# A change to a kernel

A Trainium2 kernel in raw Bass. Each change is traced through the code before it is run; then its result is given, and at the end why.

## The inputs

From the reference program:

~~~python
D_MODEL = 1024
BATCH = 1
SEQ = 256
DEPTH = 1
RET_HEADS = 4
RET_V_DIM = D_MODEL // 2 // RET_HEADS
RET_QK_DIM = RET_V_DIM // 2
RET_CHUNK = 128
ATT_HEAD_DIM = 64
ATT_HEADS = D_MODEL // 2 // ATT_HEAD_DIM
DILATED_CONFIGS = ((128, 1), (512, 4), (2048, 16))
N_EXPERTS = 16
EC_CAPACITY_FACTOR = 2
D_FF_EXPERT = 2048
RET_QK_W = RET_HEADS * RET_QK_DIM
RET_V_W = RET_HEADS * RET_V_DIM
ATT_W = ATT_HEADS * ATT_HEAD_DIM
MIX_WIDTH = RET_V_W + ATT_W
IN_PROJ_WIDTH = 2 * RET_QK_W + 2 * RET_V_W + 3 * ATT_W
RMS_EPS = 1e-6
GN_EPS = 1e-5
MASK_VALUE = -1e30
DEPTH_2 = 2
P_DIM = 256
D_FF = 2816
ML_HEADS = 4
ML_QK_DIM = 64
ML_V_DIM = 128
ML_CHUNK = 64
SW_Q_HEADS = 8
SW_KV_HEADS = 2
SW_HEAD_DIM = 64
WINDOW = 128
REL_BUCKETS = 32
REL_MAX_DIST = 128
EPS = 1e-6
ML_QK_W = ML_HEADS * ML_QK_DIM
ML_V_W = ML_HEADS * ML_V_DIM
SW_Q_W = SW_Q_HEADS * SW_HEAD_DIM
SW_KV_W = SW_KV_HEADS * SW_HEAD_DIM
_drawn_inputs = setup_inputs
def setup_inputs(seed=0):
    out = dict(first_inputs(seed))
    for name, value in second_inputs(seed + 1).items():
        if name != "x":
            out[name + "_2"] = value
    return out
def setup_inputs(seed=0):
    import zlib
    import numpy as np
    out = dict(_drawn_inputs(seed))
    spreads = {}
    factors = {'g_pre_mix': 3.146,
     'g_post_ffn': 8.0,
     'b_igate_2': 200.0,
     'ml_out_norm_2': 3.366,
     'q_norm_2': 8.0,
     'k_norm_2': 8.0,
     'sinks_2': 198.662,
     'ple_norm_2': 52.507,
     'rel_bias_2': 2.764,
     'ffn2_norm_2': 3.596}
    for name, (base, spread) in spreads.items():
        noise = np.random.default_rng([zlib.crc32(name.encode()), seed]).standard_normal(out[name].shape)
        drawn = base * np.exp(spread * noise) if base else spread * noise
        out[name] = __import__('jax').numpy.asarray(drawn.astype(out[name].dtype))
    for name, factor in factors.items():
        out[name] = (out[name] * factor).astype(out[name].dtype)
    return out
~~~

## The kernel

This version passes the check below. Parts that the changes do not touch are left out, as marked.

~~~python
import numpy as np
import concourse.bass as bass
from concourse import mybir
from contextlib import ExitStack
F32 = mybir.dt.float32
ROUNDED = mybir.dt.float32r
ALU = mybir.AluOpType
ACT = mybir.ActivationFunctionType
AX = mybir.AxisListType
P = 128
D = 1024
TOK = 256
NT = TOK // P
KT = D // P
# ... lines 15 to 25 left out
HALF = D // 2
# ... lines 27 to 30 left out
IN_PIECES = [("ak", 2048), ("aq", 1536), ("av", 2560), ("rqk", 0), ("rv", 512), ("rg", 1024)]
ADA_AFTER = {("rqk", 1): 4, ("rv", 0): 2, ("rv", 1): 6, ("rg", 1): 4}
# ... lines 33 to 42 left out
FIRST_UNIT = {name: 4 * i for i, (name, _) in enumerate(IN_PIECES)}
FIRST_UNIT["out"] = 4 * len(IN_PIECES)
FIRST_UNITS = FIRST_UNIT["out"] + KT
FIRST_SLOT = [POS_IN[name, half] for name, _ in IN_PIECES for half in range(2)] + list(range(POS_WOUT, POS_LAYER))
# ... lines 47 to 124 left out
class InOrder:
    def __init__(self, engine, program):
        self.engine, self.program, self.open = engine, program, False
    def settle(self):
        if self.open:
            self.engine.drain()
            self.open = False
    def wait_ge(self, signal, value):
        self.settle()
        self.program.wait_ge(signal, value)
# ... lines 135 to 143 left out
def build(nc, a, const, skew, mod_rows, out):
    ctx = ExitStack()
    with ctx:
        S = Signals(nc, ctx)
# ... lines 148 to 184 left out
        PS = ctx.enter_context(nc.psum_tensor("PS", [P, 8, 512], F32))
# ... lines 186 to 240 left out
        b_late = Region(5 * D).take(2, 512)
# ... lines 242 to 244 left out
        rg = first.take(NT, HALF)
# ... lines 246 to 253 left out
        rg_tanh = rg
# ... lines 255 to 333 left out
        def _(sp):
# ... lines 335 to 350 left out
            def small_fills(name):
# ... lines 352 to 359 left out
                elif name == "aq":
                    for g in range(4):
                        sp.dma_start(b_late[32 * g:32 * g + 32], a["b_ada"][0, ADA_WIDTH:3 * ADA_WIDTH].rearrange(
                            "(i g n) -> g i n", i=2, g=4)[g].partition_broadcast(32)).then_inc(S["late_full"], 16)
                    sp.dma_start(cst[:, P:NKEPT], const[:, P:NKEPT]).then_inc(S["const_full"], 16)
                elif name == "av":
                    for i, gain in enumerate(("g_post_mix", "g_pre_ffn", "g_post_ffn")):
# ... lines 367 to 372 left out
            for name, col in IN_PIECES:
                for half in range(2):
                    fill(POS_IN[name, half], w_in[:, 4 * half:4 * half + 4, col:col + 512])
                    for _ in range(ADA_AFTER.get((name, half), 0)):
# ... lines 377 to 402 left out
            def group_fills(q, peeled):
                for r in range(GROUP):
                    at = r * EXPERT_SLOTS
                    for part, w in enumerate(("w_gate_e", "w_up_e")):
# ... lines 407 to 420 left out
            for l in range(LAYERS):
# ... lines 422 to 458 left out
                for j, (col, width) in enumerate(Z_PIECES):
                    for half in range(2):
                        fill(POS_LAYER + OFF_Z + 2 * j + half, z[:, 4 * half:4 * half + 4, col:col + width],
# ... lines 462 to 476 left out
        def _(pool):
# ... lines 478 to 486 left out
            def inverse_root(need, turn, src, eps, signal):
                pool.wait_ge(S[need], turn)
                n = src.shape[1]
                nc.gpsimd.tensor_tensor(src, src, eps[:, 0:n], ALU.add)
                nc.gpsimd.drain()
# ... lines 492 to 497 left out
            for i in range(2):
                pool.wait_ge(S["ada_row"], 2 + i)
# ... lines 500 to 511 left out
            def scaled_root(name, scale, l):
                inverse_root("mean_squares", squares_turn(name, l), ms[:, :], eps_rms, "row_roots")
                nc.gpsimd.drain()
# ... lines 515 to 530 left out
        def _(program):
# ... lines 532 to 542 left out
            for i, name in enumerate(("ret_decay_fwd", "ret_decay_bwd")):
# ... lines 544 to 566 left out
            activation(lg_a, lg_a, ACT.Ln, bias=1.0).then_inc(S["lg_ln"], 1)
            first_hi(0)
            act.wait_ge(S["mod_cols"], 1)
            for k in range(KT):
                last = activation(hT[:, k, :], PS[:, k // 2, (k % 2) * TOK:(k % 2) * TOK + TOK], ACT.Identity,
                                  scale=scale_m[:, k:k + 1], bias=shift_m[:, k:k + 1])
                if k % 2 == 0:
                    last = activation(hT_split[:, 0, k, :], hT[:, k, :], ACT.Copy)
                last.then_inc(S["h_rows"], 1)
                if k % 2 == 1 and k < 6:
                    first_hi(k // 2 + 1)
            first_hi(4, 5)
            for h in range(RET_H):
                act.wait_ge(S["decay_arg"], h + 1)
                activation(decay[:, h, :], decay[:, h, :], ACT.Exp).then_inc(S["decay"], 1)
            first_hi(6, 7)
            act.wait_ge(S["piece_done"], 1)
            activation(akT.rearrange("p a n -> p (a n)"), two_banks(4), ACT.Copy).then_inc(S["cols_copied"], 1)
            act.wait_ge(S["rep"], 1)
            activation(rep, PS[0:SW_H, 6, 0:3 * P], ACT.Copy).then_inc(S["rep_copied"], 1)
            first_hi(*range(8, 16))
            def att_exp(h):
                act.wait_ge(S["att_scores"], h + 1)
                for t in range(NT):
                    last = activation(scores[:, h % 2, t * TOK:(t + 1) * TOK], scores[:, h % 2, t * TOK:(t + 1) * TOK],
                                        ACT.Exp, bias=att_stat[:, 0, h, t:t + 1],
                                        accum_out=att_stat[:, 1, h, t:t + 1])
                last.then_inc(S["att_p"], 1)
            def att_copy(h):
                act.wait_ge(S["att_t"], h + 1)
                if h >= 2:
                    act.wait_ge(S["att_av"], h - 1)
                activation(scores[:, 2 + h % 2, :], PS[:, 6, :], ACT.Copy).then_inc(S["att_pT"], 1)
            def gate_tanh(t):
                act.wait_ge(S["rg_done"], t + 1)
                activation(rg_tanh[:, t, :], PS[:, 4 + t, :], ACT.Tanh, scale=0.5).then_inc(S["rg_tanh"], 1)
            att_exp(0)
            att_exp(1)
            att_copy(0)
            att_copy(1)
            act.wait_ge(S["piece_done"], 4)
            activation(qkT.rearrange("p a n -> p (a n)"), two_banks(0), ACT.Copy).then_inc(S["cols_copied"], 1)
            att_exp(2)
            att_exp(3)
            for h in range(2, ATT_H, 2):
                att_copy(h)
                if h == 2:
                    first_hi(16, 17, 18, 19)
                elif h == 6:
                    gate_tanh(0)
                att_copy(h + 1)
                if h + 2 < ATT_H:
                    att_exp(h + 2)
                    att_exp(h + 3)
                if h == 4:
                    first_hi(20, 21, 22, 23)
            def y_hi(bank, k):
# ... lines 624 to 634 stand in the diff
            for t in range(NT):
                act.wait_ge(S["mixed"], t + 1)
                square_sum(two_banks(2 * t), t, ms_post, unread(t))
                if t == 1:
                    act.wait_ge(S["first_T"], 7)
                    activation(hT[:, :, 0:P], two_banks(4).rearrange("p (k n) -> p k n", k=KT), ACT.Copy).then_inc(
                        S["first_hT"], 1)
                act.wait_ge(S["x_mid"], t + 2)
                square_sum(x[:, t, :], t, ms, unread(t))
            activation(hn_split[:, 0, 0, :], hn[:, 0, :], ACT.Copy).then_inc(S["hn_hi"], 1)
            act.wait_ge(S["first_T"], 8)
            activation(hT[:, 0:4, P:TOK], PS[:, 6, :].rearrange("p (k n) -> p k n", k=4), ACT.Copy).then_inc(
                S["first_hT"], 1)
            activation(hn_split[:, 0, 1, :], hn[:, 1, :], ACT.Copy).then_inc(S["hn_hi"], 1)
            act.wait_ge(S["logits"], 1)
            act.wait_ge(S["logits_max"], 1)
            for t in range(NT):
                last = activation(aff[:, t, :], PS[:, 0, NE * t:NE * t + NE], ACT.Exp,
                                    bias=rt_stat[:, 0, t:t + 1], accum_out=rt_stat[:, 1, t:t + 1])
            last.then_inc(S["aff_exp"], 1)
            act.wait_ge(S["gathered"], 1)
            activation(group_rows[:, 0:512], PS[:, 6, :], ACT.Copy).then_inc(S["xeT"], 1)
            program.dma_start(p_("ffn1"), a["ffn1_norm_2"][0].rearrange("(p k) -> p k", k=KT)).then_inc(
                S["gain_full"], 16)
            def hidden_rows(q):
                for r in range(GROUP):
                    before = BIG + q * GROUP_SLOTS + r * EXPERT_SLOTS
                    act.wait_ge(S["big_used"], before + KT // 2)
                    activation(e_tanh, PS[:, 2, :], ACT.Tanh, scale=0.5).then_inc(S["e_tanh"], 1)
                    act.wait_ge(S["e_tr"], q * GROUP + r + 1)
                    activation(e_hT.rearrange("p s n -> p (s n)"), PS[:, 4, :], ACT.Copy).then_inc(S["e_hT"], 1)
                    if r == 0 and isinstance(q, int):
                        act.wait_ge(S["big_used"], before + KT + 1)
                        act.wait_ge(S["xe"], 1)
                        for half in range(2):
                            last = activation(xeT[:, 4 * half:4 * half + 4, 0:P],
                                              PS[:, 6 + half, :].rearrange("p (k n) -> p k n", k=4), ACT.Copy)
                        last.then_inc(S["xeT"], 1)
                    act.wait_ge(S["big_used"], before + EXPERT_SLOTS)
                    activation(Y_e, PS[:, 5, 0:TOK], ACT.Copy).then_inc(S["y_copied"], 1)
                    if r == 0 and isinstance(q, int):
                        for k in range(0, KT, 2):
                            act.wait_ge(S["gathered"], 5 + k + 1)
                            activation(xeT[:, k, P:NE * CAP], PS[:, LATE_BANK[k % 4], 0:NE * CAP - P],
                                       ACT.Copy).then_inc(S["xeT"], 1)
                        act.wait_ge(S["gathered"], 5 + KT)
            hidden_rows(0)
            for q in act.loop(NQ, 1):
                hidden_rows(q)
            for t, (signal, turn) in enumerate((("combined_first", 1), ("combined", 1))):
                act.wait_ge(S[signal], turn)
                square_sum(two_banks(6 * t), t, ms_post, arena[:, 6 * D:7 * D])
            def split_hi(u, weights, slot_pos, first_use, base, fills):
                if u >= UNIT_BUFFERS or base > FIRST_UNITS:
                    act.wait_ge(S["unit_used"], base + (u - UNIT_BUFFERS + 1))
                if first_use:
                    act.wait_ge(S[f"slot{slot_pos % R}_full"], fills + 16 * (slot_pos // R + 1))
# ... lines 692 to 872 left out
        def _(program):
# ... lines 874 to 891 left out
            def ada_row(chunk, bias):
                dve.wait_ge(S["ada_done"], chunk + 1)
                tt(ada_rows[chunk], PS[:, 7, :], bias, ALU.add).then_inc(S["ada_row"], 1)
            dve.wait_ge(S["pre_full"], 80)
            ada_row(0, b_rows)
# ... lines 897 to 903 left out
            def first_lo(*ns):
                for n in ns:
                    dve.wait_ge(S["unit_hi"], n + 1)
                    tt(unit(1, n), first_part(n), unit(0, n).bitcast(F32), ALU.subtract).then_inc(S["unit_split"], 1)
            for k in range(KT):
# ... lines 909 to 911 left out
                tt(hT_split[:, 1, k, :], hT[:, k, :], hT_split[:, 0, k, :].bitcast(F32), ALU.subtract).then_inc(
                    S["first_hT"], 1)
                if k % 2 == 0:
                    first_lo(k // 2)
            first_lo(4, 5)
# ... lines 917 to 924 left out
            first_lo(6, 7, 8, 9)
            for done, b, dst in ((2, 0, aqT), (3, 2, av)):
# ... lines 927 to 929 left out
                if done == 2:
                    first_lo(*range(10, 14))
# ... lines 932 to 935 left out
                dve.wait_ge(S["att_s"], h + 1)
                if h >= 2:
                    dve.wait_ge(S["att_t"], h - 1)
                s_h = scores[:, h % 2, :].rearrange("p (t n) -> p t n", t=NT)
                stt(s_h, PS[:, 4 + h % 2, :].rearrange("p (t n) -> p t n", t=NT), DH ** -0.5, att_bias,
                    ALU.mult, ALU.add)
                dve.run(V.tensor_reduce, att_stat[:, 0, h, :], s_h, AX.X, ALU.max, negate=True).then_inc(S["att_scores"], 1)
            def ret_weight(h):
                dve.wait_ge(S["ret_s"], h + 1)
                stt(decay[:, h, :], PS[:, h % 2, :], RET_DK ** -0.5, decay[:, h, :], ALU.mult,
                    ALU.mult).then_inc(S["ret_w"], 1)
            att_scores(0)
            att_scores(1)
            first_lo(14, 15)
            att_scores(2)
            att_scores(3)
            first_lo(16, 17, 18, 19)
            att_scores(4)
            att_scores(5)
            dve.wait_ge(S["late_full"], 112)
            dve.wait_ge(S["piece_done"], 5)
            dve.run(V.tensor_copy, rv.rearrange("p a n -> p (a n)"),
                    PS[:, 0:2, :].rearrange("p b n -> p (b n)")).then_inc(S["in_copied"], 1)
            ada_row(1, b_late[:, 0, :])
            att_scores(6)
            dve.wait_ge(S["decay"], RET_H)
            ret_weight(0)
            ret_weight(1)
            att_scores(7)
            dve.wait_ge(S["rep_copied"], 1)
            dve.run(V.tensor_copy, rep_kept, rep).then_inc(S["rep_copied"], 1)
            ret_weight(2)
            ret_weight(3)
            first_lo(20, 21, 22, 23)
            dve.wait_ge(S["ret_y"], 1)
            ret_out = PS[:, 0:2, :].rearrange("p t (h d) -> p t h d", h=RET_H)
            by_head = lambda v: v.rearrange("p (t h) -> p t h", t=NT)
            dve.run(V.reduce_sum, by_head(head_mean[:, :]), ret_out, AX.X)
            ts(head_mean[:, :], head_mean[:, :], -1.0 / RET_DV, None, ALU.mult)
            yc = heads(hn[:, :, 0:HALF], RET_H)
            tt(yc, ret_out, wide_of(by_head(head_mean[:, :]), RET_DV), ALU.add).then_inc(S["gn_read"], 1)
            stt(heads(hn[:, :, HALF:D], RET_H), yc, 1.0 / RET_DV, yc, ALU.mult, ALU.mult)
            dve.run(V.reduce_sum, by_head(head_ms[:, :]), heads(hn[:, :, HALF:D], RET_H), AX.X).then_inc(S["var_ret"], 1)
            dve.wait_ge(S["att_p"], ATT_H)
            dve.run(V.reciprocal, att_stat[:, 2, :, :], att_stat[:, 1, :, :])
            dve.wait_ge(S["att_av"], ATT_H)
            tt(heads(hn[:, :, HALF:D], ATT_H), heads(PS[:, 2:4, :], ATT_H),
               wide_of(att_stat[:, 2, :, :].rearrange("p h t -> p t h"), DH), ALU.mult).then_inc(S["y_rows"], 1)
            first_lo(24, 25)
            dve.wait_ge(S["head_roots"], 1)
            tt(yc, yc, wide_of(by_head(head_ms[:, :]), RET_DV), ALU.mult)
            def gated_y(t):
                dve.wait_ge(S["rg_tanh"], t + 1)
                stt(rg[:, t, :], rg_tanh[:, t, :], 1.0, PS[:, 4 + t, :], ALU.add, ALU.mult)
                stt(hn[:, t, 0:HALF], hn[:, t, 0:HALF], 0.5, rg[:, t, :], ALU.mult, ALU.mult).then_inc(S["y_rows"], 1)
            def y_lo(turn, bank, k):
                dve.wait_ge(S["h_rows"], KT + turn)
# ... lines 993 to 1005 stand in the diff
            dve.wait_ge(S["mod_full"], 32)
            tt(mod[:, 2, :], mod[:, 2, :], g_post, ALU.mult)
            stt(mod[:, 4, :], mod[:, 4, :], 1.0, g_pre_f, ALU.add, ALU.mult)
            tt(mod[:, 5, :], mod[:, 5, :], g_post_f, ALU.mult).then_inc(S["x_mid"], 1)
            for t in range(NT):
                dve.wait_ge(S["mean_squares"], norm_turn(f"post{t}"))
                tt(hn[:, t, :], PS[:, 2 * t:2 * t + 2, :].rearrange("p b n -> p (b n)"), mod[:, 2, :], ALU.mult)
                dve.wait_ge(S["row_roots"], norm_turn(f"post{t}"))
                stt(x[:, t, :], hn[:, t, :], ms_post[:, t:t + 1], x[:, t, :], ALU.mult, ALU.add).then_inc(S["x_mid"], 1)
                tt(hn[:, t, :], x[:, t, :], mod[:, 4, :], ALU.mult)
                dve.wait_ge(S["row_roots"], norm_turn(f"moe{t}"))
                stt(hn[:, t, :], hn[:, t, :], ms[:, t:t + 1], mod[:, 3, :], ALU.mult, ALU.add).then_inc(S["h_moe"], 1)
            def add_normed(gate, signal, apart):
                for t in range(NT):
                    dve.wait_ge(S["mean_squares"], norm_turn(f"last{t}"))
                    tt(hn[:, t, :], PS[:, apart * t:apart * t + 2, :].rearrange("p b n -> p (b n)"), gate, ALU.mult)
                    dve.wait_ge(S["row_roots"], norm_turn(f"last{t}"))
                    last = stt(x[:, t, :], hn[:, t, :], ms_post[:, t:t + 1], x[:, t, :], ALU.mult, ALU.add)
                    last.then_inc(S[signal], 1)
            for t in range(NT):
                if t == 1:
                    dve.wait_ge(S["first_T"], 8)
                    dve.run(V.tensor_copy, hT[:, 4:8, P:TOK], PS[:, 7, :].rearrange("p (k n) -> p k n", k=4)).then_inc(
                        S["first_hT"], 1)
                dve.wait_ge(S["hn_hi"], t + 1)
                last = tt(hn_split[:, 1, t, :], hn[:, t, :], hn_split[:, 0, t, :].bitcast(F32), ALU.subtract)
            last.then_inc(S["hn_split"], 1)
            dve.wait_ge(S["logits"], 1)
            dve.run(V.tensor_reduce, rt_stat[:, 0, :], PS[:, 0, 0:NT * NE].rearrange("p (t e) -> p t e", t=NT), AX.X, ALU.max,
                            negate=True).then_inc(S["logits_max"], 1)
            dve.wait_ge(S["aff_exp"], 1)
            dve.run(V.reciprocal, rt_stat[:, 2, :], rt_stat[:, 1, :])
            tt(aff, aff, wide_of(rt_stat[:, 2, :], NE), ALU.mult).then_inc(S["selected"], 1)
            dve.wait_ge(S["select_T"], 1)
            for i in range(CAP // 8):
                left = PS[0:NE, 1, 0:TOK] if i == 0 else affT[0:NE, :]
                dve.run(V.max, top8[0:NE, :], left)
                dve.run(V.match_replace, affT[0:NE, :], top8[0:NE, :], left, -1.0)
            ts(chosen[0:NE, :], affT[0:NE, :], -1.0, None, ALU.is_equal)
            dve.run(V.tensor_tensor_scan, count[0:NE, :], chosen[0:NE, :], zeros[0:NE, :], 0.0, ALU.add, ALU.add)
            tt(affT[0:NE, :], count[0:NE, :], chosen[0:NE, :], ALU.mult).then_inc(S["selected"], 1)
            dve.wait_ge(S["select_T"], 2)
            for first, last_e in ((0, GROUP), (GROUP, NE)):
                for t in range(NT):
                    last = tt(onehot_rounded[:, t, first:last_e, :],
                              con("cap_iota").unsqueeze(1).to_broadcast([P, last_e - first, CAP]),
                              wide_of(PS[:, 2, t * NE + first:t * NE + last_e], CAP), ALU.is_equal)
                last.then_inc(S["selected"], 1)
            dve.wait_ge(S["gathered"], 2)
            dve.run(V.tensor_copy, group_rows[:, 512:D], PS[:, 7, :]).then_inc(S["xeT"], 1)
            for half in range(2):
                dve.wait_ge(S["gathered"], 2 + half + 1)
                last = dve.run(V.tensor_copy, xe[:, 4 * half:4 * half + 4, :],
                               PS[:, 6 + half, :].rearrange("p (k n) -> p k n", k=4)[:, :, 0:CAP])
            last.then_inc(S["xe"], 1)
            for t in range(NT):
                last = tt(gated[:, t, :, :], onehot_rounded[:, t, :, :].bitcast(F32), wide_of(aff[:, t, :], CAP), ALU.mult)
# ... lines 1063 to 1091 left out
            def row_of_roots(name, turn):
                dve.wait_ge(S["root_row"], turn)
# ... lines 1094 to 1149 left out
            def add_rows(name, scale, signal, l, off, between=None):
                bank = 0 if name == "mixed" else 4
                for t in range(NT):
# ... lines 1153 to 1158 left out
                    stt(x[:, t, :], PS[:, bank + 2 * t:bank + 2 * t + 2, :].rearrange("p b n -> p (b n)"), scale(t),
                        x[:, t, :], ALU.mult, ALU.add).then_inc(S[signal], 1)
            by_root = lambda t: ms_scaled[:, t:t + 1]
            for l in range(LAYERS):
# ... lines 1163 to 1198 left out
                for i, dst in enumerate((sq[:, :, 384:512], sk, sv)):
# ... lines 1200 to 1330 left out
                def gated_rows(t, gate, bank):
                    stt(gate[:, t, :], gate[:, t, :], 1.0, PS[:, bank:bank + 2, :].rearrange("p b n -> p (b n)"),
# ... lines 1333 to 1385 left out
        def _(pe):
# ... lines 1387 to 1389 left out
            def transpose_rows(name, src, need, l, alone=tuple(range(KT))):
                def turn(ks, t):
# ... lines 1392 to 1396 left out
                turn(alone, 0)
                pe.wait_ge(S[need], NT * l + 2)
                for b in range(4):
                    turn([k for k in (b, b + 4) if k not in alone], 0) if b not in alone else None
                    turn((b, b + 4), 1).then_inc(S["turned"], 1)
# ... lines 1402 to 1406 left out
                last.then_inc(S["root_row"], 1)
            hT_tile = lambda k, t: hT[:, k, t * P:(t + 1) * P]
            pe.wait_ge(S["c_wide"], 1)
            def ada_product(i):
                chunk, k = i // KT, i % KT
                full(POS_ADA[i])
                for g in range(4):
                    last = mm(PS[32 * g:32 * g + 32, 7, :], c_wide[:, k, :],
                              slot(POS_ADA[i], SLOT)[:, 512 * g:512 * g + 512], start=(k == 0), stop=(k == KT - 1),
                              tile_position=(0, 32 * g))
                last.then_inc(S["slot_used"], 1)
            def ada_products(first, n):
                for i in range(first, first + n):
                    if i == 2 * KT:
                        pe.wait_ge(S["ada_row"], 2)
                    ada_product(i)
                    if i % KT == KT - 1:
                        pe.drain().then_inc(S["ada_done"], 1)
            for i in range(4):
                ada_product(i)
            pe.wait_ge(S["ident_full"], 16)
            pe.wait_ge(S["xn"], NT)
            for k in range(KT):
                for t in range(NT):
                    last = nc.tensor.transpose(PS[:, k // 2, (k % 2) * TOK + t * P:(k % 2) * TOK + (t + 1) * P],
                                               hn[:, t, k * P:(k + 1) * P], ident)
            last.then_inc(S["first_T"], 1)
            ada_products(4, 4)
            pe.wait_ge(S["pre_full"], 80)
            nc.tensor.transpose(PS[:, 5, 0:KT], g_pre_rows, ident[0:KT, 0:KT])
            pe.wait_ge(S["ada_row"], 1)
            for j in range(4):
                last = nc.tensor.transpose(PS[:, 6, j * P:(j + 1) * P], ada_rows[0][:, j * P:(j + 1) * P], ident)
            last.then_inc(S["first_T"], 1)
            def split_mm(out, lhs, rhs, start, stop, **flags):
                passes = [mm(out, lhs[i], rhs[j], start=start and i + j == 0, stop=stop and i == 1, **flags)
                          for i, j in ((0, 0), (0, 1), (1, 0))]
                return passes[0], passes[-1]
            h_rows = lambda k, t: [hT_split[:, i, k, t * P:(t + 1) * P] for i in range(2)]
            def take_first(n):
                pe.wait_ge(S["unit_split"], n + 1)
            def in_units(name, half):
                for n in (FIRST_UNIT[name] + 2 * half, FIRST_UNIT[name] + 2 * half + 1):
                    for kk in range(2):
                        yield n, kk, 2 * (n - FIRST_UNIT[name]) + kk, [unit(i, n, 2, 512)[:, kk, :] for i in range(2)]
            def in_columns(name, bank, half):
                for n, kk, k, w in in_units(name, half):
                    if kk == 0:
                        take_first(n)
                    if name == "ak":
                        pe.wait_ge(S["first_hT"], k + 1)
                    for part in range(4):
                        first_, last = split_mm(
                            PS[:, bank + part // 2, (part % 2) * TOK:(part % 2) * TOK + TOK],
                            [v[:, part * P:(part + 1) * P] for v in w], [hT_split[:, i, k, :] for i in range(2)],
                            start=(k == 0 and part % 2 == 0), stop=(k == KT - 1 and part % 2 == 1), skip_group_check=True)
                        if n % 2 == 1 and kk + part == 0:
# ... lines 1464 to 1471 stand in the diff
                        first_, last = split_mm(PS[:, bank + t, :], h_rows(k, t), w, start=(k == 0), stop=(k == KT - 1))
                        if n % 2 == 1 and kk + t == 0:
                            first_.then_inc(S["slot_used"], 1)
                    if kk == 1 and 1 in tiles:
                        last.then_inc(S["unit_used"], 1)
                return last
            def piece_end():
                pe.drain().then_inc(S["piece_done"], 1)
            for half in range(2):
                in_columns("ak", 4, half)
            piece_end()
            pe.wait_ge(S["relb_full"], 32)
            mm(PS[0:SW_H, 6, 0:3 * P], relb[:, :], bucket[0:BUCKETS + 1, :], start=True, stop=True).then_inc(S["rep"], 1)
            for half in range(2):
                in_columns("aq", 0, half)
            piece_end()
            for half in range(2):
                in_rows("av", 2, half)
            piece_end()
            pe.wait_ge(S["cols_copied"], 1)
            pe.wait_ge(S["in_copied"], 1)
            def att_s(h):
                lo = 64 * (h % 2)
                for t in range(NT):
                    last = mm(PS[:, 4 + h % 2, t * TOK:(t + 1) * TOK], aqT[lo:lo + 64, h // 2, t * P:(t + 1) * P],
                              akT[lo:lo + 64, h // 2, :], start=True, stop=True)
                last.then_inc(S["att_s"], 1)
            def att_turn(h):
                pe.wait_ge(S["att_p"], h + 1)
                if h >= 1:
                    pe.wait_ge(S["att_pT"], h)
                for st in range(NT):
                    for t in range(NT):
                        last = nc.tensor.transpose(PS[:, 6, st * TOK + t * P:st * TOK + (t + 1) * P],
                                                   scores[:, h % 2, t * TOK + st * P:t * TOK + (st + 1) * P], ident)
                last.then_inc(S["att_t"], 1)
            def att_av(h):
                pe.wait_ge(S["att_pT"], h + 1)
                for t in range(NT):
                    for st in range(NT):
                        last = mm(PS[:, 2 + t, h * DH:(h + 1) * DH],
                                  scores[:, 2 + h % 2, st * TOK + t * P:st * TOK + (t + 1) * P],
                                  av[:, st, h * DH:(h + 1) * DH], start=(st == 0), stop=(st == NT - 1))
                last.then_inc(S["att_av"], 1)
            def ret_s(h):
                lo = 64 * (h % 2)
                for st in range(NT):
                    last = mm(PS[:, h % 2, st * TOK:(st + 1) * TOK], qkT[lo:lo + 64, 2 + h // 2, st * P:(st + 1) * P],
                              qkT[lo:lo + 64, h // 2, :], start=True, stop=True)
                last.then_inc(S["ret_s"], 1)
            pe.wait_ge(S["rep_copied"], 1)
            att_s(0)
            att_s(1)
            in_columns("rqk", 0, 0)
            pe.wait_ge(S["in_copied"], 2)
            for h in range(ATT_H):
                att_turn(h)
                if h % 2 == 1 and h + 2 < ATT_H:
                    att_s(h + 1)
                    att_s(h + 2)
                if h >= 1:
                    att_av(h - 1)
                if h == 0:
                    in_columns("rqk", 0, 1)
                    piece_end()
                elif h == 1:
                    ada_products(8, 4)
                elif h == 2:
                    pe.wait_ge(S["cols_copied"], 2)
                    in_rows("rv", 0, 0)
                    ada_products(12, 2)
                elif h == 3:
                    in_rows("rv", 0, 1)
                    piece_end()
                    ada_products(14, 2)
                elif h == 4:
                    pe.wait_ge(S["in_copied"], 3)
                    ret_s(0)
                    ret_s(1)
                elif h == 5:
                    ada_products(16, 4)
                    for g in (2, 3):
                        pe.wait_ge(S["ret_w"], g - 1)
                        ret_s(g)
                elif h == 6:
                    pe.wait_ge(S["ret_w"], RET_H)
                    for t in range(NT):
                        for g in range(RET_H):
                            for st in range(NT):
                                last = mm(PS[:, t, g * P:(g + 1) * P], decay[:, g, st * TOK + t * P:st * TOK + (t + 1) * P],
                                          rv[:, st, g * P:(g + 1) * P], start=(st == 0), stop=(st == NT - 1))
                    last.then_inc(S["ret_y"], 1)
                    in_rows("rg", 4, 0, (0,))
                    in_rows("rg", 4, 1, (0,)).then_inc(S["rg_done"], 1)
# ... lines 1566 to 1573 stand in the diff
            def y_turns(first, bank):
                for k in range(first, first + 4):
                    for t in range(NT):
                        last = y_turn(k, t, bank)
                    if k % 2 == 1:
                        last.then_inc(S["first_T"], 1)
            def out_rows(t, ks):
                for k in ks:
                    n = FIRST_UNIT["out"] + OUT_ORDER.index(k)
                    if t == 0:
                        take_first(n)
                    for half in range(2):
                        first_, last = split_mm(PS[:, 2 * t + half, :], h_rows(k, t),
                                                [unit(i, n)[:, 512 * half:512 * half + 512] for i in range(2)],
                                                start=(k == 4), stop=(k == 3))
                        if t + half == 0 and n % 2 == 1:
                            first_.then_inc(S["slot_used"], 1)
                    if t == 1:
                        last.then_inc(S["unit_used"], 1)
# ... lines 1593 to 1602 stand in the diff
            pe.wait_ge(S["first_hT"], KT + 4)
            out_rows(0, range(4)).then_inc(S["mixed"], 1)
            out_rows(1, range(4))
            pe.drain().then_inc(S["mixed"], 1)
            def moe_turn(t):
                pe.wait_ge(S["h_moe"], t + 1)
                for k in range(KT):
                    last = nc.tensor.transpose(PS[:, 4 + 2 * t + k // 4, (k % 4) * P:(k % 4 + 1) * P], hn[:, t, k:D:KT], ident)
                last.then_inc(S["first_T"], 1)
            def logits(t):
                pe.wait_ge(S["first_hT"], KT + 5 + 2 * t)
                for k in range(KT):
                    last = mm(PS[:, 0, t * NE:(t + 1) * NE], hT_tile(k, t), w_router[:, k, :], start=(k == 0),
                              stop=(k == KT - 1))
                return last
            moe_turn(0)
            pe.wait_ge(S["router_full"], 16)
            pe.wait_ge(S["const_full"], 48)
            logits(0)
            moe_turn(1)
            logits(1).then_inc(S["logits"], 1)
            pe.wait_ge(S["selected"], 1)
            for t in range(NT):
                last = nc.tensor.transpose(PS[0:NE, 1, t * P:(t + 1) * P], aff[:, t, :], ident)
            last.then_inc(S["select_T"], 1)
            pe.wait_ge(S["selected"], 2)
            for t in range(NT):
                last = nc.tensor.transpose(PS[:, 2, t * NE:(t + 1) * NE], affT[0:NE, t * P:(t + 1) * P],
                                           ident[0:NE, 0:NE])
            last.then_inc(S["select_T"], 1)
            pe.wait_ge(S["hn_split"], 1)
            pe.wait_ge(S["selected"], 3)
            def gather(out, k, first, last_e):
                for t in range(NT):
                    for i in range(2):
                        last = mm(out, hn_split[:, i, t, k:D:KT],
                                  onehot_rounded[:, t, first:last_e, :].rearrange("p e c -> p (e c)"),
                                  start=(t + i == 0), stop=(t + i == NT))
                return last
            for half in range(2):
                for t in range(NT):
                    for i in range(2):
                        last = mm(PS[:, 6 + half, :], onehot_rounded[:, t, 0:GROUP, :].rearrange("p e c -> p (e c)"),
                                  hn_split[:, i, t, 512 * half:512 * half + 512], start=(t + i == 0), stop=(t + i == NT))
                last.then_inc(S["gathered"], 1)
            pe.wait_ge(S["xeT"], 2)
            for k in range(KT):
                last = nc.tensor.transpose(PS[:, 6 + k // 4, (k % 4) * P:(k % 4 + 1) * P], group_rows[:, k:D:KT], ident)
                if k % 4 == 3:
                    last.then_inc(S["gathered"], 1)
            def gather_rest():
                pe.wait_ge(S["selected"], 4)
                pe.wait_ge(S["xeT"], 3)
                for k in range(KT):
                    if k == 4:
                        pe.wait_ge(S["xeT"], 3 + 4)
                    gather(PS[:, LATE_BANK[k % 4], 0:NE * CAP - P], k, GROUP, NE).then_inc(S["gathered"], 1)
                pe.wait_ge(S["xeT"], 3 + KT)
                for bank in LATE_BANK:
                    last = mm(PS[:, bank, 0:2], zeros[0:1, 0:P], zeros[0:1, 0:2], start=True, stop=False,
# ... lines 1663 to 1665 left out
            def combine(e, signals=(None, None)):
                pe.wait_ge(S["GT_group"], e + 1)
                pe.wait_ge(S["y_copied"], e + 1)
                for turn in range(2):
                    if turn == 1:
                        last.then_inc(S["gathered"], 1)
                        pe.wait_ge(S["gathered"], 5 + KT + 2 * e + 2)
                    for t in range(NT):
                        for n in range(2):
                            g = 2 * n + (t + turn) % 2
# ... lines 1676 to 1679 left out
                        if turn == 1 and signals[t] is not None:
# ... lines 1681 to 1735 left out
            for l in range(LAYERS):
# ... lines 1737 to 1743 left out
                def halves_product(us, first_k, n_k, width, outs, turn=None, by_bank=1):
                    per_unit = half_slot(0, width)[1] // width
                    for n, u in enumerate(us):
                        take(u)
                        for kk in range(per_unit):
                            k = first_k + n * per_unit + kk
                            if turn is not None:
                                pe.wait_ge(S["hT"], KT * turn + (k + 1))
                            w = [unit(i, u, per_unit, width)[:, kk, :] for i in range(2)]
                            for m, (out_, lhs, rhs) in enumerate(outs(w, k)):
# ... lines 1754 to 1762 left out
                def rows_split(off, n_k, banks, k_at=0, turn=None, last_k=None):
                    halves_product(stage_units(off, n_k // 2, 0, last_k), 0, n_k, D, lambda w, k: [
                        (PS[:, banks + 2 * t + n, :], hT_rows(k_at + k, t), columns(w, 512 * n, 512 * n + 512))
                        for t in range(NT) for n in range(2)], turn)
                def tile_rows(us, ks, t, n_k, bank, lhs, turn=None):
                    for k, u in zip(ks, us):
                        if t == 0:
                            take(u)
                            if turn is not None:
                                pe.wait_ge(S["hT"], KT * turn + (k + 1))
                        for n in range(2):
                            first, last = split_mm(PS[:, bank + n, :], lhs(k, t),
# ... lines 1775 to 1781 left out
                def rows_by_tile(off, turn, bank):
                    rows_split(off, KT, bank, turn=turn, last_k=4)
                    us = stage_units(off, 4, 4, KT)
                    tile_rows(us, range(4, KT), 0, KT, bank, hT_rows, turn).then_inc(S["rows_done"], 1)
                    tile_rows(us, range(4, KT), 1, KT, bank + 2, hT_rows)
                def ffn(off, hidden, base, turn, name):
                    def first_up(base, turn):
                        pe.wait_ge(S["unit_split"], base + 2 * off + 2)
                        for k in range(KT):
                            pe.wait_ge(S["hT"], KT * turn + (k + 1))
# ... lines 1792 to 1798 left out
                    def up(c, base):
                        for part in range(2):
                            n = 2 * off + gate_unit(c) + part
                            pe.wait_ge(S["unit_split"], base + (n + 1))
                            for k in range(KT):
# ... lines 1804 to 1808 left out
                                else:
                                    bank = 2 * (c % 2) + part
                                    first = mm(PS[:, bank, :].rearrange("p (i n) -> p i n", i=2), w[0], hT_split[:, :, k, :],
                                               start=(k == 0), stop=False, skip_group_check=True)
                                    last = mm(PS[:, bank, 0:TOK], w[1], hT_split[:, 0, k, :], start=False,
# ... lines 1814 to 1817 left out
                    def down(c, hidden, base):
# ... lines 1819 to 1821 left out
                        for t in range(NT):
                            for half in range(2):
                                first, last = split_mm(
                                    PS[:, 4 + 2 * t + half, :],
                                    [hid_split[:, i, c % 2, t * P:(t + 1) * P] for i in range(2)],
                                    [unit(i, n)[:, 512 * half:512 * half + 512] for i in range(2)],
                                    start=False, stop=False, skip_group_check=True)
                                if t + half == 0 and c % 2 == 1:
# ... lines 1830 to 1833 left out
                    first_up(base, turn)
# ... lines 1835 to 1851 left out
                def ple_up(t, n, bank):
                    for j in range(2):
                        last = mm(PS[:, bank, :], pT[:, j, t * P:(t + 1) * P],
# ... lines 1855 to 1860 left out
                def piece(j, outs, first=0, last=4, turn=None, by_bank=1):
                    halves_product(stage_units(OFF_Z + 2 * j, 2, first, last), 2 * first, KT, Z_PIECES[j][1], outs,
                                   turn, by_bank)
                def z_rows(bank, lo, hi):
                    return lambda w, k: [(PS[:, bank + t, 0:hi - lo], hT_rows(k, t), columns(w, lo, hi))
                                         for t in range(NT)]
                piece(0, lambda w, k: [(PS[:, 6 + part // 2, (part % 2) * TOK:(part % 2 + 1) * TOK],
                                        columns(w, part * P, (part + 1) * P), hT_cols(k))
                                       for part in range(4)], turn=turned_turn("mix", l), by_bank=2)
# ... lines 1870 to 1962 left out
                def branch_T(src, lo, bank):
                    for k in range(4):
                        for t in range(NT):
                            last = nc.tensor.transpose(
                                PS[:, bank + k // 2, (k % 2) * TOK + t * P:(k % 2) * TOK + (t + 1) * P],
# ... lines 1968 to 2015 left out
                for n in range(2):
                    for k, u in enumerate(wb):
# ... lines 2018 to 2080 left out
~~~

## The check

Each version is built for the chip and then run in the instruction-level simulator with its race detector on. The run must end, and the outputs must be finite and agree with the reference within bounds. A version can fail by a data race, a semaphore race, a deadlock, NaN or inf, wrong values, a read of memory that it has not written, or a refusal by the build. The simulator fills memory that was never written with NaN and refuses most reads of bytes that still belong to an earlier tile.

## Change 1, to the kernel above

~~~diff
--- before.py
+++ after.py
@@ -624,11 +624,13 @@
                 activation(hT_split[:, 0, k:k + 2, :].rearrange("p k n -> p (k n)"), PS[:, bank, :], ACT.Copy).then_inc(
                     S["h_rows"], 1)
             first_hi(24, 25, 26)
-            gate_tanh(1)
-            for turn, (bank, k) in enumerate(((0, 4), (1, 6), (4, 0), (5, 2))):
+            for turn, (bank, k) in enumerate(((2, 4), (3, 6), (4, 0), (5, 2))):
                 act.wait_ge(S["first_T"], 3 + turn)
+                if turn == 1:
+                    act.wait_ge(S["rg_done"], 2)
                 y_hi(bank, k)
                 if turn == 1:
+                    gate_tanh(1)
                     first_hi(27)
             first_hi(28, 29, 30, 31)
             unread = lambda t: scores[:, 2 * t:2 * t + 2, :].rearrange("p a n -> p (a n)")
@@ -993,13 +995,13 @@
                 tt(hT_split[:, 1, k:k + 2, :].rearrange("p k n -> p (k n)"), PS[:, bank, :],
                    hT_split[:, 0, k:k + 2, :].rearrange("p k n -> p (k n)").bitcast(F32), ALU.subtract).then_inc(
                     S["first_hT"], 1)
-            y_lo(1, 0, 4)
-            y_lo(2, 1, 6)
+            ada_row(2, b_late[:, 1, :])
+            y_lo(1, 2, 4)
             first_lo(26)
+            y_lo(2, 3, 6)
             gated_y(0)
             first_lo(27)
             gated_y(1)
-            ada_row(2, b_late[:, 1, :])
             y_lo(3, 4, 0)
             y_lo(4, 5, 2)
             first_lo(28, 29, 30, 31)
@@ -1464,8 +1466,10 @@
                             first_.then_inc(S["slot_used"], 1)
                     if kk == 1:
                         last.then_inc(S["unit_used"], 1)
-            def in_rows(name, bank, half, tiles=range(NT)):
+            def in_rows(name, bank, half, tiles=range(NT), of=(0, 1)):
                 for n, kk, k, w in in_units(name, half):
+                    if n % 2 not in of:
+                        continue
                     if kk == 0 and 0 in tiles:
                         take_first(n)
                     for t in tiles:
@@ -1566,8 +1570,8 @@
                 else:
                     in_rows("rg", 4, 0, (1,))
             att_av(ATT_H - 1)
-            in_rows("rg", 4, 1, (1,))
-            pe.drain().then_inc(S["rg_done"], 1)
+            ada_products(20, 4)
+            in_rows("rg", 4, 1, (1,), (0,))
             def y_turn(k, t, bank):
                 return nc.tensor.transpose(PS[:, bank + (k % 4) // 2, (k % 2) * TOK + t * P:(k % 2) * TOK + (t + 1) * P],
                                            hn[:, t, k * P:(k + 1) * P], ident)
@@ -1593,10 +1597,13 @@
                 return last
             pe.wait_ge(S["gn_read"], 1)
             pe.wait_ge(S["y_rows"], 1)
-            y_turns(4, 0)
-            ada_products(20, 4)
+            y_turns(4, 2)
+            in_rows("rg", 4, 1, (1,), (1,))
+            pe.drain().then_inc(S["rg_done"], 1)
+            pe.wait_ge(S["first_hT"], KT + 1)
+            out_rows(0, range(4, 6))
             pe.wait_ge(S["first_hT"], KT + 2)
-            out_rows(0, range(4, KT))
+            out_rows(0, range(6, KT))
             pe.wait_ge(S["y_rows"], 3)
             y_turns(0, 4)
             out_rows(1, range(4, KT))
~~~

### Trace

1. Hunks.
 - ACT: `gate_tanh(1)` moves from before the y_hi loop into turn 1. The loop banks change from (0, 1, 4, 5) to (2, 3, 4, 5), and turn 1 gains `act.wait_ge(S["rg_done"], 2)`.
 - DVE: `ada_row(2, ...)` moves ahead of `y_lo(1, 2, 4)`. `y_lo(2, 3, 6)` now follows `first_lo(26)`.
 - PE `in_rows`: new argument `of`, filtering on n % 2.
 - PE tail: `ada_products(20, 4)` (bank 7, `slot_used`, `ada_done`) moves up, and only part of rg half 1 runs before the turns.
 - PE: `y_turns(4, 2)` uses banks 2 and 3, then the other rg part and its drain. `out_rows(0, 4..5)` waits `first_hT` KT+1, and `out_rows(0, 6..7)` waits KT+2.

2. Does the split cover all of rg tile 1? `IN_PIECES` puts "rg" at index 5, so FIRST_UNIT is 20. Half 1 yields n = 22 (k = 4, 5) and n = 23 (k = 6, 7). `(0,)` takes n = 22 and `(1,)` takes n = 23, each once. `start=(k == 0)` ran in half 0 at h = 7, and `stop=(k == KT - 1)` falls in n = 23. The group sits in bank 5; the transposes between go to banks 2 and 3, so a start there does not clear bank 5's bits (the Trainium skill's PSUM page limits the clear to the bank written). `take_first` is skipped for tiles (1,), but tile 0 already waited for units 22 and 23 at h = 6. `unit_used` rises to 23 after n = 22 and to 24 after n = 23, in unit order. Coverage is complete.

3. Does `y_hi` overwrite `hT_split` while rg still reads it? `y_hi(2, 4)` writes `hT_split[:, 0, 4:6]`, and n = 22 reads k = 4, 5. ACT waits `first_T` 3, incremented by the k = 5 transpose, which PE issues after n = 22. The Trainium skill's TensorE page says matmuls start and complete in program order, and a transpose is a matmul in transpose mode, so those reads are over. `y_hi(3, 6)` writes k = 6, 7, which n = 23 reads. `first_T` 4 precedes n = 23, so it would not suffice; the added `act.wait_ge(S["rg_done"], 2)` does, since that increment rides `pe.drain()` after n = 23. The low halves wait `h_rows` KT+1 and KT+2, hence follow. Turns 2 and 3 write k = 0..3 after `y_rows` 3, later still. Ordered.

4. Are banks 2 and 3 free for the turns? `att_av` wrote them. DVE reads `PS[:, 2:4, :]` in the `tt` that raises `y_rows` to 1, and PE waits `pe.wait_ge(S["y_rows"], 1)` before `y_turns(4, 2)`. k = 4, 5 land in bank 2 (`first_T` 3) and k = 6, 7 in bank 3 (`first_T` 4). ACT reads bank 2 while PE writes bank 3, which are different banks. `y_lo(1, 2, 4)` follows `y_hi` through `h_rows`, so ACT and DVE do not read one bank together. `out_rows(1, ...)` later starts banks 2 and 3 after PE passed `first_hT` KT+2, when both low passes have read them. The transposed columns, `hn` HALF..D, are the ones `y_rows` 1 announces. Bank use closes.

5. Can `out_rows(0, range(4, 6))` write banks 0 and 1 that early? Their last readers are the retention `reduce_sum` and the `tt` carrying `gn_read`, and PE waits `gn_read` 1. The operands at k = 4, 5 need both halves; `first_hT` reaches 8 in the opening loop and 9 only at `y_lo(1)`, which itself follows `y_hi`. The later ACT increments of `first_hT` wait `first_T` 7, so they cannot supply 9 or 10. For k = 6, 7 the wait of 10 means `y_lo(2)`. The start stays at k = 4, and the second call continues the group. `out_rows(1, range(4, KT))` still comes later in PE order.

6. Bank 4 and 5 users. `gate_tanh(0)` and `gated_y(0)` read bank 4, and PE writes bank 5 with n = 23: different banks. `gate_tanh(1)` reads bank 5 after `rg_done` 2. `gated_y(1)` waits `rg_tanh` 2, and `y_turns(0, 4)` waits `y_rows` 3. Nothing touches a shared bank at once.

7. Deadlock walk. UNIT_BUFFERS is not printed; a tight value of 4 is tried.
 - ACT `first_hi(24, 25, 26)` needs `unit_used` 21, 22, 23. PE reaches 22 at h = 7 and 23 after n = 22, which runs before the tail's waits on `gn_read`, `y_rows` and `first_hT`. Had all of half 1 been delayed, unit 26 could have stalled ACT; the split avoids that.
 - DVE `first_lo(24, 25)` follows `y_rows` 1, so PE's wait is already satisfiable.
 - DVE `ada_row(2)` waits `ada_done` 3, raised by `ada_products(20, 4)` before the turns.
 - `y_lo(1)` gets `h_rows` 9 after `first_T` 3. `first_lo(26)` gets unit 26.
 - `y_lo(2)` needs ACT past `rg_done` 2; PE runs n = 23 and the drain before waiting `first_hT` 9. No cycle.
 - `first_hi(27)` needs `unit_used` 24, present after n = 23. DVE `first_lo(27)` follows `gated_y(0)`, whose `rg_tanh` 1 is old.
 - PE `out_rows(0, 6..7)` takes up to `unit_split` 28, given by `first_lo(27)`. `gated_y(1)` then gives `y_rows` 3, and turns 3 and 4 proceed.
 A larger buffer count only loosens these.

8. Does moving the ada slots upset the ring? `ADA_AFTER` places the last four ada fills after rg half 1. That rg slot's `slot_used` increment occurs at n = 23, kk + t = 0, in the tile 0 run at h = 6. Ada slots 20..23 come next, then the out slots at n = 25 and onward, the same release order as before. The tile 1 calls never have kk + t = 0, so nothing is counted twice.

9. Ada data. `ada_products(20, 4)` continues chunk 2 (k = 4..7) in bank 7, begun at h = 5 after `ada_row` 2. DVE reads bank 7 only after the drain's `ada_done` 3. The bias `b_late[:, 1, :]` was covered by `late_full` 112 before `ada_row(1)`. Does writing `ada_rows[2]` before `gated_y` hit live bytes, or does Pool, released earlier at `ada_row` 3, refill memory still in use? The layout of `ada_rows` and `mod` and Pool lines 500 to 511 are left out, so this stays unseen. By then the attention reads and `ret_y` have ended, since DVE waited `att_av` ATT_H. The `rg` rows, `hn` and `hT_split` remain live, and no printed line shows either destination overlapping them.

10. New reads by name: `hn`, `hT_split` and the units keep their writers, and dtypes and shapes are unchanged. `gate_tanh(1)` writing `rg` later only delays `rg_tanh` 2, which `gated_y(1)` waits for.

11. Weighing: no printed line yields a fault. The riskiest new access is `y_hi(3, 6)` overwriting `hT_split` k = 6, 7 against rg unit 23, closed by `act.wait_ge(S["rg_done"], 2)`. The residual doubt is the earlier `ada_row(2)` in unseen layout. The forecast is that the version should pass.

Verdict before the run: it passes the check (chance of passing: 82 in 100).

### Result

The version passed the check. It also gave the right result on a Trainium2 chip.

## Why change 1 passed

A near version failed with a data race:

~~~text
PsumBankConflict: PSUM bank conflict (core 0): PE WRITE(PS) and the earlier Activation READ(PS) both use PSUM bank 1, partitions 0-31, and nothing orders them: the earlier instruction is Activation instruction #89 and engine PE is only synchronized with Activation instructions through #88.
Prior Instruction I-1400 : ACT Activation wait:S[rg_done]>=2 out=[dt.float32r@hT_split_50_set+1536:[[4096, 128], [1, 512]]] in=[dt.float32@PS_set+512:[[4096, 128], [1, 512]], 0, 1, 0] func=ActivationFunctionType.Copy  update:S[h_rows]++1
[cut]
~~~

From that version to this one:

~~~diff
--- before.py
+++ after.py
@@ -625,5 +625,5 @@
                     S["h_rows"], 1)
             first_hi(24, 25, 26)
-            for turn, (bank, k) in enumerate(((0, 4), (1, 6), (4, 0), (5, 2))):
+            for turn, (bank, k) in enumerate(((2, 4), (3, 6), (4, 0), (5, 2))):
                 act.wait_ge(S["first_T"], 3 + turn)
                 if turn == 1:
@@ -997,7 +997,7 @@
                     S["first_hT"], 1)
             ada_row(2, b_late[:, 1, :])
-            y_lo(1, 0, 4)
+            y_lo(1, 2, 4)
             first_lo(26)
-            y_lo(2, 1, 6)
+            y_lo(2, 3, 6)
             gated_y(0)
             first_lo(27)
@@ -1598,5 +1598,5 @@
             pe.wait_ge(S["gn_read"], 1)
             pe.wait_ge(S["y_rows"], 1)
-            y_turns(4, 0)
+            y_turns(4, 2)
             in_rows("rg", 4, 1, (1,), (1,))
             pe.drain().then_inc(S["rg_done"], 1)
~~~

The change starts the output product early. `out_rows(0, range(4, 6))` is issued after only `pe.wait_ge(S["first_hT"], KT + 1)`, and its two halves write `PS[:, 2 * t + half, :]` with t = 0, so banks 0 and 1. `first_hT` 9 comes from `y_lo(1, ...)`, which follows only the first `y_hi`; the second `y_hi` may still be reading.

That is harmless here because `y_turns(4, 2)` puts k = 4, 5 in bank 2 and k = 6, 7 in bank 3, and the copies use `((2, 4), (3, 6), ...)`. Banks 0 and 1 then have only the retention readers, ended by `gn_read`. Banks 2 and 3 are not written again until `out_rows(1, range(4, KT))`, after `first_hT` KT + 2.

The near version differs only in those banks. Its second `y_hi` read bank 1, and the message shows that Activation read (#89, the copy with `wait:S[rg_done]>=2`) against a PE write of bank 1, with PE synchronized only through #88. The PE writer is not named, but that read waits for `rg_done` 2, and the first PE instructions after that drain to write bank 1 are those of `out_rows(0, range(4, 6))` with half = 1. The old kernel used banks 0 and 1 safely because all of `out_rows(0, range(4, KT))` waited for KT + 2. The deciding rule, two engines unordered on one bank and partitions, is in the message and the PSUM page.

The trace in hindsight. Steps 4 and 5 decided it: they place the turns in banks 2 and 3, the early product in banks 0 and 1, and close the latter with `gn_read` 1. The final step named another risk, the overwrite of `hT_split` against unit 23, as the riskiest; the near version broke instead on the bank under the early product. Step 7 tried a guessed UNIT_BUFFERS of 4, and its units 24 to 27 rest on the unprinted OUT_ORDER; step 9 left the `ada_rows` and Pool layout open. The passing run shows no fault from the earlier `ada_row(2)` there, and the separate chip run gave the right result.

To carry over. When a wait is lowered so that a matmul group starts after only part of its operands is ready, check which PSUM banks that group writes against the banks the remaining parts are still being copied from.
